# A change to a kernel

A Trainium2 kernel in Tile. Each change is traced through the code before it is run; then its result is given, and at the end why.

## The inputs

From the reference program:

~~~python
D_MODEL = 1024
BATCH = 1
SEQ = 1024
DEPTH = 1
GRID_W = 64
N_HEADS = 8
HEAD_DIM = 64
ATTN_WIDTH = N_HEADS * HEAD_DIM
CONV_WIDTH = D_MODEL // 2
CONV_K = 3
WIN_ROWS_MAX = 8
WIN_COLS = 16
Q_COL_BLOCK = 16
KEY_COL_SPAN = 32
D_FF = 4 * D_MODEL
EPS = 1e-6
NEG_INF = -1e30
PROJ_SPLITS = [ATTN_WIDTH, ATTN_WIDTH, ATTN_WIDTH, CONV_WIDTH, CONV_WIDTH, CONV_WIDTH, D_MODEL]
PROJ_WIDTH = 3 * ATTN_WIDTH + 3 * CONV_WIDTH + 2 * D_MODEL
kernel_name = "hybrid_natten2d_shortconv_gated_encoder"
_drawn_inputs = setup_inputs
def setup_inputs(seed: int = 0) -> dict:
    key = jax.random.key(seed)
    ks = jax.random.split(key, 16)
    f32 = jnp.float32
    def nrm(k, shape, scale):
        return jax.random.normal(k, shape, f32) * scale
    return {
        "x": nrm(ks[0], (BATCH, SEQ, D_MODEL), 1.0),
        "norm1_g": 1.0 + nrm(ks[1], (DEPTH, D_MODEL), 0.02),
        "w_in": nrm(ks[2], (DEPTH, D_MODEL, PROJ_WIDTH), D_MODEL ** -0.5),
        "q_norm_g": 1.0 + nrm(ks[3], (DEPTH, HEAD_DIM), 0.02),
        "k_norm_g": 1.0 + nrm(ks[4], (DEPTH, HEAD_DIM), 0.02),
        "rpb": nrm(ks[5], (DEPTH, N_HEADS, 2 * WIN_ROWS_MAX - 1, 2 * WIN_COLS - 1), 0.5),
        "conv_w": nrm(ks[6], (DEPTH, CONV_K, CONV_WIDTH), CONV_K ** -0.5),
        "w_attn_branch": nrm(ks[7], (DEPTH, ATTN_WIDTH, D_MODEL), ATTN_WIDTH ** -0.5),
        "w_conv_branch": nrm(ks[8], (DEPTH, CONV_WIDTH, D_MODEL), CONV_WIDTH ** -0.5),
        "w_o": nrm(ks[9], (DEPTH, D_MODEL, D_MODEL), D_MODEL ** -0.5),
        "norm2_g": 1.0 + nrm(ks[10], (DEPTH, D_MODEL), 0.02),
        "w_mlp_in": nrm(ks[11], (DEPTH, D_MODEL, D_FF), D_MODEL ** -0.5),
        "w_mlp_out": nrm(ks[12], (DEPTH, D_FF, D_MODEL), D_FF ** -0.5),
    }
def setup_inputs(seed=0):
    import zlib
    import numpy as np
    out = dict(_drawn_inputs(seed))
    spreads = {}
    factors = {'norm1_g': 2.842, 'q_norm_g': 22.906, 'k_norm_g': 28.354, 'norm2_g': 12.19, 'rpb': 34.065}
    for name, (base, spread) in spreads.items():
        noise = np.random.default_rng([zlib.crc32(name.encode()), seed]).standard_normal(out[name].shape)
        drawn = base * np.exp(spread * noise) if base else spread * noise
        out[name] = __import__('jax').numpy.asarray(drawn.astype(out[name].dtype))
    for name, factor in factors.items():
        out[name] = (out[name] * factor).astype(out[name].dtype)
    return out
~~~

## The kernel

This version passes the check below.

~~~python
from contextlib import ExitStack
from itertools import islice
import numpy as np
import concourse.bass as bass
import concourse.tile as tile
from concourse import mybir
from concourse.bass_isa import ReduceOp
from concourse._compat import with_exitstack
F32 = mybir.dt.float32
F16 = mybir.dt.float16
I32 = mybir.dt.int32
AF = mybir.ActivationFunctionType
OP = mybir.AluOpType
AX = mybir.AxisListType.X
D = 1024
S = 1024
H = 8
HD = 64
FF = 4096
EPS = 1e-6
NEG = -1e30
EXP = 0x7F800000
@with_exitstack
def encoder_block(ctx: ExitStack, tc: tile.TileContext, x, g1, w_in, gq, gk, rel, masks, conv_w,
                  w_a, w_b, w_o, g2, w_1, w_2, out):
    nc = tc.nc
    V, A, G, T, SP = nc.vector, nc.scalar, nc.gpsimd, nc.tensor, nc.sync
    base = ctx.enter_context(tc.tile_pool(name="base", bufs=1))
    rawp = ctx.enter_context(tc.tile_pool(name="rawp", bufs=5))
    wsp = ctx.enter_context(tc.tile_pool(name="wsp", bufs=2))
    psum = ctx.enter_context(tc.tile_pool(name="psum", bufs=2, space=bass.MemoryType.PSUM))
    ctx.enter_context(tc.manual_schedule())
    def bank(tag):
        return psum.tile([128, 512], F32, name="ps_" + tag, tag=tag)
    def bank16(tag):
        return psum.tile([128, 1024], F16, name="ps16_" + tag, tag=tag)
    ring, rc = ["d", "s", "o", "t"], [0]
    def anybank():
        rc[0] += 1
        return bank(ring[rc[0] % 4])
    sc = base.tile([128, 512], F32, name="sc")
    sci = sc.bitcast(I32)
    area = {"keep": [0, 0, 128], "prep": [128, 128, 224], "tmp": [224, 224, 512]}
    def cols_of(kind, n):
        a = area[kind]
        if a[1] + n > a[2]:
            assert kind != "keep"
            a[1] = a[0]
        a[1] += n
        return slice(a[1] - n, a[1])
    def keep(n=1):
        return cols_of("keep", n)
    def tmp(n=1):
        return cols_of("tmp", n)
    def at(c, i, n=1):
        return slice(c.start + i, c.start + i + n)
    def mul(a, b, out=None):
        out = out or tmp(a.stop - a.start)
        V.tensor_tensor(sc[:, out], sc[:, a], sc[:, b], op=OP.mult)
        return out
    def pow2(mx, top, s, inv, floor=True):
        if floor:
            V.tensor_scalar(sc[:, mx], sc[:, mx], 1e-30, None, op0=OP.max)
            yield
        V.tensor_scalar(sci[:, inv], sci[:, mx], EXP, None, op0=OP.bitwise_and)
        yield
        V.tensor_scalar(sci[:, s], sci[:, inv], -1.0, float((254 + top) << 23), op0=OP.mult, op1=OP.add)
        V.tensor_scalar(sci[:, inv], sci[:, inv], 1.0, float(-top * (1 << 23)), op0=OP.mult, op1=OP.add)
        yield
    fg, bg = [], []
    def advance(g):
        try:
            next(g)
            return True
        except StopIteration:
            return False
    def step(n=1):
        for _ in range(n):
            for g in list(fg):
                if not advance(g):
                    fg.remove(g)
    def tick(n=1):
        for _ in range(n):
            while bg and not advance(bg[0]):
                bg.pop(0)
    def drain():
        while fg:
            step()
    def flush():
        while bg:
            tick()
            step()
    late = []
    def unit(mms, post=None, steps=0, ticks=0):
        for ps, l, r, a, b in mms:
            T.matmul(ps, l, r, start=a, stop=b)
        settle()
        if post:
            late.append(post)
        for i in range(max(steps, ticks)):
            if i < steps:
                step()
            if i < ticks:
                tick()
    def settle():
        while late:
            late.pop(0)()
    wpool = {"ws": wsp}
    loads, loaded, done, vhome = [], [0], [0], []
    def load_upto(n):
        while loaded[0] < min(n, len(loads)):
            ch, p = loads[loaded[0]]
            loaded[0] += 1
            t = rawp.tile([128, 1024], F32, name="raw")
            k, w = ch.widths[p]
            for o, n1, src in ch.srcs[p]:
                SP.dma_start(t[:, :k * w].rearrange("p (k w) -> p k w", k=k)[:, :, o:o + n1], src)
            ch.raw.append(t)
    class Chunk:
        def __init__(self, srcs, widths, tag="ws", rows=None, half=None):
            self.srcs, self.tag, self.rows, self.widths = srcs, tag, rows, widths
            self.raw, self.ready, self.half = [], rows is None, half
        def prep(self):
            n = len(self.widths)
            nk = sum(k for k, _ in self.widths)
            rm, a, b, s = (cols_of("prep", i) for i in (nk, 1, 1, 1))
            self.inv = keep()
            o = 0
            for p, (k, w) in enumerate(self.widths):
                V.tensor_reduce(sc[:, at(rm, o, k)], self.raw[p][:, :k * w].rearrange("p (k w) -> p k w", k=k),
                                axis=AX, op=OP.max, apply_absolute_value=True)
                o += k
                yield
            if self.rows is not None:
                while not self.ready:
                    yield
                mul(rm, self.rows, rm)
                yield
            V.tensor_reduce(sc[:, a], sc[:, rm], axis=AX, op=OP.max)
            G.partition_all_reduce(sc[:, b], sc[:, a], 128, ReduceOp.max)
            yield
            yield from pow2(b, 14, s, self.inv)
            if self.rows is not None:
                V.tensor_scalar(sc[:, rm], sc[:, self.rows], sc[:, s], None, op0=OP.mult)
                yield
            tot = sum(k * w for k, w in self.widths)
            if self.half is not None:
                if not self.half:
                    vhome.append(wsp.tile([128, 2, 2, tot], F16, name="w16_v", tag="ws"))
                self.parts = vhome[0][:, self.half]
            else:
                self.parts = wpool[self.tag].tile([128, 2, tot], F16, name="w16_" + self.tag, tag=self.tag)
            f = o = 0
            todo = []
            for p, (k, w) in enumerate(self.widths):
                if self.rows is None:
                    todo.append((p, [(0, k * w, s.start)], f))
                else:
                    todo.append((p, [(i * w, w, rm.start + o + i) for i in range(k)], f))
                f += k * w
                o += k
            prev = None
            for it in todo + [None]:
                if prev:
                    p, parts, f = prev
                    for o, m, c in parts:
                        V.scalar_tensor_tensor(self.parts[:, 1, f + o:f + o + m], self.raw[p][:, o:o + m],
                                               sc[:, c:c + 1], self.parts[:, 0, f + o:f + o + m],
                                               op0=OP.mult, op1=OP.subtract)
                    done[0] += 1
                    load_upto(done[0] + 5)
                if it:
                    p, parts, f = it
                    for o, m, c in parts:
                        A.activation(self.parts[:, 0, f + o:f + o + m], self.raw[p][:, o:o + m], AF.Copy,
                                     scale=sc[:, c:c + 1])
                prev = it
                yield
    def push(*chunks):
        for ch in chunks:
            bg.append(ch.prep())
    def tiles_of(w):
        return w.rearrange("(k p) c -> p k c", p=128)
    win, wo, wa, wb, w1, w2 = (tiles_of(w) for w in (w_in, w_o, w_a, w_b, w_1, w_2))
    def cols(w, cs, kp=2):
        srcs = []
        for p in range(8 // kp):
            o, l = 0, []
            for c, n in cs:
                l.append((o, n, w[:, kp * p:kp * p + kp, c:c + n]))
                o += n
            srcs.append(l)
        return srcs, [(kp, sum(n for _, n in cs))] * (8 // kp)
    rowsA, rowsB, rowsM = keep(4), keep(4), keep(8)
    rowsH = [keep(4) for _ in range(8)]
    cV = [Chunk(*cols(win, [(1024 + 256 * j, 256)], 4), half=j) for j in range(2)]
    cQ, cK = (Chunk(*cols(win, [(c, 512)])) for c in (0, 512))
    cConv = [Chunk(*cols(win, [(2048 + 128 * j, 128), (2560 + 128 * j, 128), (1536 + 128 * j, 128)]))
             for j in range(4)]
    cG = [Chunk(*cols(win, [(3072 + 256 * j, 256), (4096 + 256 * j, 256)])) for j in range(4)]
    cA = [Chunk([[(0, 256, wa[:, :, 256 * j:256 * j + 256])]], [(4, 256)], "wa", rowsA) for j in range(4)]
    cB = [Chunk([[(0, 256, wb[:, :, 256 * j:256 * j + 256])]], [(4, 256)], "wb", rowsB) for j in range(4)]
    cO = [Chunk(*cols(wo, [(512 * j, 512)]), rows=rowsM) for j in range(2)]
    c1 = [Chunk(*cols(w1, [(512 * j, 512)])) for j in range(8)]
    c2 = [Chunk([[(0, 1024, w2[:, 4 * j + k:4 * j + k + 1, :])] for k in range(4)], [(1, 1024)] * 4,
                rows=rowsH[j]) for j in range(8)]
    order = cV + [cQ, cK] + cConv
    for j in range(4):
        order += [cG[j], cA[j], cB[j]]
    order += cO + [c1[0], c1[1], c2[0]]
    for j in range(2, 8):
        order += [c1[j], c2[j - 1]]
    order += [c2[7]]
    for ch in order:
        for p in range(len(ch.widths)):
            loads.append((ch, p))
    pqk, pln = ExitStack(), ExitStack()
    wqk = pqk.enter_context(tc.tile_pool(name="pqk", bufs=2, side="right"))
    w1p = pln.enter_context(tc.tile_pool(name="pln", bufs=2, side="right"))
    xt = {}
    def load_x(b):
        xt[b] = w1p.tile([128, D], F32, name="xt", bufs=3)
        SP.dma_start(xt[b], x[b * 128:(b + 1) * 128, :])
    def bcast(dst, src, n):
        SP.dma_start(dst, bass.AP(tensor=src.tensor, offset=src.offset, ap=[[0, 128], [1, n]]))
    gt = w1p.tile([128, D], F32, name="gt", bufs=1)
    gqk = base.tile([128, 2, HD], F32, name="gqk")
    cw = base.tile([128, 4, 3], F32, name="cw")
    mk = base.tile([128, 2, 384], F32, name="mk")
    load_x(0)
    bcast(gt, g1, D)
    load_upto(2)
    load_x(1)
    load_upto(4)
    load_x(2)
    bcast(gqk[:, 0], gq, HD)
    bcast(gqk[:, 1], gk, HD)
    load_upto(5)
    SP.dma_start(cw, conv_w)
    SP.dma_start(mk, masks)
    idi = base.tile([128, 128], I32, name="idi")
    ident = base.tile([128, 128], F16, name="ident")
    G.iota(idi, pattern=[[1, 128]], base=0, channel_multiplier=-1)
    V.tensor_scalar(ident, idi, 0.0, None, op0=OP.is_equal)
    UT = base.tile([128, 2, 8, S], F16, name="uT", tag="U")
    QD = base.tile([128, 4, 2, 2, S], F16, name="qD", tag="Q")
    KD = base.tile([128, 8, S], F16, name="kD", tag="K")
    VT = base.tile([128, 8, 2, 512], F16, name="vT", tag="V")
    def gain(g, top, s, inv):
        m = tmp()
        V.tensor_reduce(sc[:, m], g, axis=AX, op=OP.max, apply_absolute_value=True)
        yield
        V.tensor_scalar(sc[:, m], sc[:, m], 2.0 ** -20, None, op0=OP.max)
        yield
        yield from pow2(m, top, s, inv, floor=False)
    def rstd(ss, n, y):
        k = ss.stop - ss.start
        v, q = tmp(k), tmp(k)
        V.tensor_scalar(sc[:, v], sc[:, ss], 1.0 / n, EPS, op0=OP.mult, op1=OP.add)
        A.activation(sc[:, q], sc[:, v], AF.Sqrt)
        yield
        V.reciprocal(sc[:, y], sc[:, q])
        yield
        V.scalar_tensor_tensor(sc[:, q], sc[:, y], -0.5, sc[:, y], op0=OP.mult, op1=OP.mult)
        yield
        mul(q, v, q)
        yield
        V.scalar_tensor_tensor(sc[:, y], sc[:, q], 1.5, sc[:, y], op0=OP.add, op1=OP.mult)
        yield
    def ln_vec(pool, xin, g, s, res, eng):
        us = pool.tile([128, D], F32, name="us")
        ss, y = tmp(), tmp()
        A.activation(us, xin, AF.Square, accum_out=sc[:, ss])
        yield
        yield from rstd(ss, D, y)
        mul(y, s, y)
        yield
        V.scalar_tensor_tensor(us, xin, sc[:, y], g, op0=OP.mult, op1=OP.mult)
        u16 = pool.tile([128, 2, D], F16, name="u16")
        A.activation(u16[:, 0], us, AF.Copy)
        yield
        eng.tensor_tensor(u16[:, 1], us, u16[:, 0], op=OP.subtract)
        res.append(u16)
    def ln_trans(u16, b, dst):
        for s in range(2):
            pt = bank16("t")
            for k in range(8):
                T.transpose(pt[:, k * 128:(k + 1) * 128], u16[:, s, k * 128:(k + 1) * 128], ident)
            o = dst[:, s, :, b * 128:(b + 1) * 128]
            i = pt.rearrange("p (k t) -> p k t", k=8)
            if s == 0:
                A.activation(o, i, AF.Copy)
            else:
                V.tensor_copy(o, i)
    PASSES = ((0, 0), (0, 1), (1, 0))
    def group(ps, pairs):
        return [(ps, l, r, i == 0, i == len(pairs) - 1) for i, (l, r) in enumerate(pairs)]
    def tok_mms(ps, act, b, ch, nk, w, c, n=512):
        return group(ps, [(act(sa, k)[:, b * 128:(b + 1) * 128], ch.parts[:, sw, k * w + c:k * w + c + n])
                          for k in range(nk) for sa, sw in PASSES])
    def ch_mms(ps, act, half, ch, nk, w, c):
        return group(ps, [(ch.parts[:, sw, k * w + c:k * w + c + 128], act(sa, k)[:, half * 512:half * 512 + 512])
                          for k in range(nk) for sw, sa in PASSES])
    actU = lambda s, k: UT[:, s, k]
    su, isu = keep(), keep()
    sgq, isgq, sgk, isgk = (keep() for _ in range(4))
    u16 = [[] for _ in range(8)]
    fg.append(gain(gt, 9, su, isu))
    fg.append(ln_vec(w1p, xt[0], gt, su, u16[0], G))
    step(5)
    push(cV[0])
    while fg:
        step(1)
        tick(1)
    fg.append(ln_vec(w1p, xt[1], gt, su, u16[1], G))
    ln_trans(u16[0][0], 0, UT)
    while bg:
        tick()
        step()
    drain()
    load_x(3)
    push(cV[1])
    fg.append(gain(gqk[:, 0], 11, sgq, isgq))
    fg.append(gain(gqk[:, 1], 11, sgk, isgk))
    def v_unit(b, j, steps, ticks):
        ps = bank("ds"[j])
        def post():
            hi, lo = (VT[:, b, s, 256 * j:256 * j + 256] for s in range(2))
            A.activation(hi, ps[:, :256], AF.Copy, scale=2.0 ** -20)
            V.scalar_tensor_tensor(lo, ps[:, :256], 2.0 ** -20, hi, op0=OP.mult, op1=OP.subtract)
        unit(tok_mms(ps[:, :256], actU, b, cV[j], 8, 256, 0, 256), post, steps, ticks)
    for b in range(8):
        if b + 2 < 8:
            fg.append(ln_vec(w1p, xt[b + 2], gt, su, u16[b + 2], G))
        v_unit(b, 0, 5, 4)
        if b == 1:
            flush()
            push(cQ)
            v_unit(0, 1, 2, 1)
        if b + 1 < 8:
            while not u16[b + 1]:
                step()
            ln_trans(u16[b + 1][0], b + 1, UT)
        if b >= 1:
            v_unit(b, 1, 5, 2)
        if b + 4 < 8:
            load_x(b + 4)
    drain()
    flush()
    pln.close()
    base2 = ctx.enter_context(tc.tile_pool(name="base2", bufs=1))
    BT = base2.tile([128, 2, 4, S], F16, name="bT", tag="B")
    pbias = ExitStack()
    wbias = pbias.enter_context(tc.tile_pool(name="pbias", bufs=2))
    cpos, cneg, cinv = keep(), keep(), keep()
    mul(isgq, isgk, cpos)
    mul(sgq, sgk, cinv)
    V.tensor_scalar(sc[:, cneg], sc[:, cpos], -0.125, None, op0=OP.mult)
    V.tensor_scalar(sc[:, cpos], sc[:, cpos], 0.125, None, op0=OP.mult)
    V.tensor_scalar(sc[:, cinv], sc[:, cinv], 8.0, None, op0=OP.mult)
    def bias_load(p):
        t = wbias.tile([128, 2, 3, 128], F32, name="bias")
        for r in range(16):
            o = (15 - r) * 8
            SP.dma_start(t[8 * r:8 * r + 8], rel[:, 2 * p:2 * p + 2, :, o:o + 128])
        m = wbias.tile([128, 2, 384], F32, name="biasm")
        return t, m
    def bias_make(t, m, e):
        te = t[:, e].rearrange("p b k -> p (b k)")
        V.scalar_tensor_tensor(te, te, sc[:, cinv], mk[:, 0], op0=OP.mult, op1=OP.add)
        G.tensor_tensor(m[:, e], te, mk[:, 1], op=OP.add)
    bias = {0: bias_load(0)}
    def qk_vec(ps, inv, g, sg, kind, res):
        qs = wqk.tile([128, 512], F32, name="qs", bufs=2)
        sq = wqk.tile([128, 512], F32, name="sq", bufs=1)
        A.activation(qs, ps, AF.Copy, scale=sc[:, inv])
        A.activation(sq, qs, AF.Square)
        yield
        ss, y = tmp(8), tmp(8)
        V.tensor_reduce(sc[:, ss], sq.rearrange("p (h d) -> p h d", h=8), axis=AX, op=OP.add)
        yield
        yield from rstd(ss, HD, y)
        V.tensor_scalar(sc[:, y], sc[:, y], sc[:, sg], None, op0=OP.mult)
        yield
        q3 = qs.rearrange("p (h d) -> p h d", h=8)
        V.tensor_tensor(q3, q3, sc[:, y][:, :, None].to_broadcast([128, 8, HD]), op=OP.mult)
        yield
        V.tensor_tensor(q3, q3, g[:, None, :].to_broadcast([128, 8, HD]), op=OP.mult)
        if kind == "q":
            t = wqk.tile([128, 2, 8, HD], F16, name="q16")
            hi, lo = t[:, 0], t[:, 1]
        else:
            t = wqk.tile([128, 8, 2, HD], F16, name="k16")
            hi, lo = t[:, :, 0], t[:, :, 1]
        A.activation(hi, q3, AF.Copy)
        yield
        V.tensor_tensor(lo, q3, hi, op=OP.subtract)
        res.append(t)
    def q_trans(t, b):
        pt = bank16("t")
        p4 = pt.rearrange("p (a s t) -> p a s t", a=4, s=2)
        for a in range(4):
            for s in range(2):
                T.transpose(p4[:, a, s], t[:, s, 2 * a:2 * a + 2].rearrange("p h d -> p (h d)"), ident)
        tok = slice(b * 128, (b + 1) * 128)
        def post():
            A.activation(QD[0:64, :, 0, :, tok], p4[0:64], AF.Copy)
            V.tensor_copy(QD[64:128, :, 1, :, tok], p4[64:128])
        late.append(post)
    def k_trans(t, b):
        pt = bank16("t")
        for h in range(8):
            T.transpose(pt[:, h * 128:(h + 1) * 128], t[:, h].rearrange("p s d -> p (s d)"), ident)
        late.append(lambda: A.activation(KD[:, :, b * 128:(b + 1) * 128],
                                         pt.rearrange("p (h t) -> p h t", h=8), AF.Copy))
    def dup():
        for a in range(4):
            A.dma_start(QD[64:128, a, 0], QD[0:64, a, 0])
            A.dma_start(QD[0:64, a, 1], QD[64:128, a, 1])
    q16 = {}
    todo = [("q", b) for b in range(8)] + [("k", b) for b in range(8)]
    def finish_qk(n):
        kind, b = todo[n]
        while not q16[n]:
            step()
        (q_trans if kind == "q" else k_trans)(q16.pop(n)[0], b)
    iqk = {}
    for n, (kind, b) in enumerate(todo):
        ch = cQ if kind == "q" else cK
        if b == 0:
            iqk[kind] = mul(isu, ch.inv, keep())
            push(cK if kind == "q" else cConv[0])
        ps = bank("do"[n % 2])
        q16[n] = []
        def post(ps=ps, kind=kind, n=n):
            fg.append(qk_vec(ps, iqk[kind], gqk[:, 0 if kind == "q" else 1], sgq if kind == "q" else sgk,
                             kind, q16[n]))
        unit(tok_mms(ps, actU, b, ch, 8, 512, 0), post, 6, 3)
        if n >= 3:
            finish_qk(n - 3)
        if n == 11:
            dup()
        if n in (5, 6):
            bias_make(*bias[0], n - 5)
        if b == 7:
            flush()
    settle()
    conv_ready = {}
    def conv_start(j):
        ch = cConv[j]
        ch.iv = mul(isu, ch.inv, keep())
        ch.cwj = cols_of("prep", 3)
        V.tensor_scalar(sc[:, ch.cwj], cw[:, j], sc[:, ch.iv], None, op0=OP.mult)
    conv_start(0)
    first = [bank("o"), bank("o")]
    for half in range(2):
        unit(ch_mms(first[half], actU, half, cConv[0], 8, 384, 0), None, 8, 0)
        finish_qk(13 + half)
    while not q16[15]:
        step()
    settle()
    finish_qk(15)
    settle()
    drain()
    pqk.close()
    p2 = ExitStack()
    w2p = p2.enter_context(tc.tile_pool(name="p2", bufs=2))
    def perm(t, half=None):
        v = t.rearrange("p (r b c) -> p b r c", r=16, b=8)
        return v if half is None else v[:, 4 * half:4 * half + 4]
    def conv_post(j, g, half, ps, d):
        ch = cConv[j]
        p3 = ps.rearrange("p (b r c) -> p b r c", b=4, r=16)
        if g == 0:
            if half == 0:
                d["z"] = w2p.tile([128, S + 2], F32, name="z", bufs=1)
                G.memset(d["z"][:, 0:1], 0.0)
                G.memset(d["z"][:, S + 1:S + 2], 0.0)
            A.activation(perm(d["z"][:, 1:S + 1], half), p3, AF.Copy, scale=sc[:, ch.iv])
            return
        if g == 1:
            zn = perm(d["z"][:, 1:S + 1], half)
            V.tensor_tensor(zn, p3, zn, op=OP.mult)
            if half == 1:
                yield
                z, c = d["z"], ch.cwj
                cv = d["cv"] = w2p.tile([128, S], F32, name="cv", bufs=1)
                A.activation(cv, z[:, 0:S], AF.Copy, scale=sc[:, at(c, 0)])
                yield
                V.scalar_tensor_tensor(cv, z[:, 1:S + 1], sc[:, at(c, 1)], cv, op0=OP.mult, op1=OP.add)
                yield
                V.scalar_tensor_tensor(cv, z[:, 2:S + 2], sc[:, at(c, 2)], cv, op0=OP.mult, op1=OP.add)
                yield
            return
        cv = d["cv"]
        V.tensor_tensor(perm(cv, half), p3, perm(cv, half), op=OP.mult)
        if half == 1:
            conv_tail.append(conv_split(j, cv))
    def conv_split(j, cv):
        ch = cConv[j]
        m, s, inv = tmp(), tmp(), tmp()
        V.tensor_reduce(sc[:, m], cv, axis=AX, op=OP.max, apply_absolute_value=True)
        yield
        yield from pow2(m, 14, s, inv)
        mul(inv, ch.iv, at(rowsB, j))
        V.tensor_scalar(cv, cv, sc[:, s], None, op0=OP.mult)
        yield
        bh, bl = (BT[:, w, j].rearrange("p (b r c) -> p b r c", b=8, r=16) for w in range(2))
        A.activation(bh, perm(cv), AF.Copy)
        yield
        V.tensor_tensor(bl, perm(cv), bh, op=OP.subtract)
    def conv_mms(j, skip=None):
        d = {}
        for g in range(3):
            for half in range(2):
                if skip and g == 0:
                    ps = skip[half]
                else:
                    ps = bank("d")
                    yield from ch_mms(ps, actU, half, cConv[j], 8, 384, 128 * g)
                conv_q.append(conv_post(j, g, half, ps, d))
    conv_q, conv_live, conv_tail = [], [], []
    def conv_step(n):
        for _ in range(n):
            while conv_live and not advance(conv_live[0]):
                conv_live.pop(0)
            if conv_tail and not advance(conv_tail[0]):
                conv_tail.pop(0)
    steps = [(p, i, e) for p in range(4) for i in range(8) for e in range(2)]
    N = len(steps)
    st, obank = {}, {}
    def rng(i):
        lo, hi = max(i - 1, 0), min(i + 1, 7)
        return lo, hi - lo + 1
    def at_qk(s):
        p, i, e = steps[s]
        lo, nb = rng(i)
        ps = bank("s")
        for w in range(2):
            T.matmul(ps[:, :nb * 128], QD[:, p, e, w, i * 128:(i + 1) * 128],
                     KD[:, 2 * p + e, lo * 128:(lo + nb) * 128], start=w == 0, stop=w == 1)
        st[s] = {"ps": ps, "n": nb * 128}
    def at_max(s):
        p, i, e = steps[s]
        d = st[s]
        t, m = bias[p]
        if 0 < i < 7:
            bm = m[:, e]
        else:
            bm = (t[:, e, 1:3] if i == 0 else t[:, e, 0:2]).rearrange("p b k -> p (b k)")
        z = d["z"] = w2p.tile([128, 384], F32, name="sz", bufs=4)
        d["mx"] = tmp()
        V.tensor_tensor_reduce(z[:, :d["n"]], d["ps"][:, :d["n"]], bm, 1.0, -3.0e38, OP.add, OP.max,
                               accum_out=sc[:, d["mx"]])
    def at_exp(s):
        d = st[s]
        nm = tmp()
        d["sm"] = tmp()
        V.tensor_scalar(sc[:, nm], sc[:, d["mx"]], sc[:, cneg], None, op0=OP.mult)
        z = d["z"][:, :d["n"]]
        A.activation(z, z, AF.Exp, scale=sc[:, cpos], bias=sc[:, nm], accum_out=sc[:, d["sm"]])
    def at_recip(s):
        d = st[s]
        d["r"] = tmp()
        V.reciprocal(sc[:, d["r"]], sc[:, d["sm"]])
    def at_hi(s):
        d = st[s]
        n = d["n"]
        V.tensor_scalar(sc[:, d["r"]], sc[:, d["r"]], 2.0 ** 14, None, op0=OP.mult)
        d["P"] = w2p.tile([128, 2, 384], F16, name="P16", bufs=3)
        A.activation(d["P"][:, 0, :n], d["z"][:, :n], AF.Copy, scale=sc[:, d["r"]])
    def at_lo(s):
        d = st[s]
        n, P = d["n"], d["P"]
        V.scalar_tensor_tensor(P[:, 1, :n], d["z"][:, :n], sc[:, d["r"]], P[:, 0, :n],
                               op0=OP.mult, op1=OP.subtract)
    def at_trans(s):
        d = st[s]
        nb = d["n"] // 128
        pt = d["pt"] = bank16("t")
        for w in range(2):
            for k in range(nb):
                o = (w * nb + k) * 128
                T.transpose(pt[:, o:o + 128], d["P"][:, w, k * 128:(k + 1) * 128], ident)
    def at_evac(s):
        d = st[s]
        nb = d["n"] // 128
        PT = d["PT"] = w2p.tile([128, 2, 3, 128], F16, name="PT", bufs=4)
        A.activation(PT[:, :, :nb].rearrange("p s k t -> p s (k t)"),
                     d["pt"][:, :2 * nb * 128].rearrange("p (s k) -> p s k", s=2), AF.Copy)
    def at_pv(s):
        p, i, _ = steps[s]
        lo, nb = rng(i)
        if i % 4 == 0:
            obank[p] = bank("o")
        O = obank[p]
        seq = [(k, sp, sv) for k in range(nb) for sp, sv in PASSES]
        for n, (k, sp, sv) in enumerate(seq):
            for e in range(2):
                hd = (2 * p + e) * HD
                T.matmul(O[64 * e:64 * e + 64, (i % 4) * 128:(i % 4 + 1) * 128],
                         VT[:, lo + k, sv, hd:hd + HD], st[s + e]["PT"][:, sp, k],
                         start=n == 0, stop=n == len(seq) - 1)
        for e in range(2):
            del st[s + e]
    def at_out(s):
        p, i, _ = steps[s]
        if i % 4 == 3:
            O = obank[p]
            half = slice((i // 4) * 512, (i // 4 + 1) * 512)
            hi, lo_ = QD[:, p, 0, 0, half], QD[:, p, 0, 1, half]
            A.activation(hi, O, AF.Copy, scale=2.0 ** -14)
            V.scalar_tensor_tensor(lo_, O, 2.0 ** -14, hi, op0=OP.mult, op1=OP.subtract)
    conv = conv_mms(0, first)
    PER = {0: 6}
    def emit(g, n):
        for ps, l, r, a, b in islice(g, n):
            T.matmul(ps, l, r, start=a, stop=b)
    for k in range(N + 9):
        p, w = min(k // 16, 3), k % 16
        if k < N and w == 0:
            if p:
                emit(conv, 1000)
                flush()
                conv_start(p)
                conv = conv_mms(p)
            push(cConv[p + 1] if p < 3 else cG[0])
        if k < N and p < 3 and w == 3:
            bias[p + 1] = bias_load(p + 1)
        if k < N and p < 3 and w in (9, 11):
            bias_make(*bias[p + 1], (w - 9) // 2)
        ok = lambda d: 0 <= k - d < N
        if ok(0):
            at_qk(k)
        emit(conv, PER.get(p, 9) // 2 + 1)
        if ok(2):
            at_recip(k - 2)
        if ok(3):
            at_lo(k - 3)
        if ok(5):
            at_evac(k - 5)
        if ok(2):
            at_hi(k - 2)
        if ok(1):
            at_max(k - 1)
        conv_step(1)
        conv_live.extend(conv_q)
        conv_q.clear()
        tick(1)
        if ok(1):
            at_exp(k - 1)
        tick(1)
        if ok(4):
            at_trans(k - 4)
        emit(conv, PER.get(p, 9) // 2)
        if k % 2 == 1 and ok(7):
            at_pv(k - 7)
        if k % 2 == 0 and ok(8):
            at_out(k - 8)
    emit(conv, 1000)
    conv_live.extend(conv_q)
    while conv_live or conv_tail:
        conv_step(1)
    flush()
    for k in range(4):
        V.tensor_scalar(sc[:, at(rowsA, k)], sc[:, cV[k // 2].inv], sc[:, isu], 2.0 ** 20, op0=OP.mult, op1=OP.mult)
    for ch in cA + cB:
        ch.ready = True
    p2.close()
    pbias.close()
    p3 = ExitStack()
    wpool["wa"] = wpool["wb"] = p3.enter_context(tc.tile_pool(name="wab", bufs=2))
    w3p = p3.enter_context(tc.tile_pool(name="p3", bufs=2))
    M = (base.tile([128, 8, S], F16, name="mH", tag="K"), base.tile([128, 8, S], F16, name="mL", tag="V"))
    push(cA[0], cB[0])
    actA = lambda s, k: QD[:, k, 0, s]
    actB = lambda s, k: BT[:, s, k]
    invG = {}
    def m_split(n, m, s):
        A.activation(M[0][:, n], m, AF.Copy, scale=sc[:, s])
        yield
        V.scalar_tensor_tensor(M[1][:, n], m, sc[:, s], M[0][:, n], op0=OP.mult, op1=OP.subtract)
    def m_done(n, m):
        mx, s = tmp(), tmp()
        V.tensor_reduce(sc[:, mx], m, axis=AX, op=OP.max, apply_absolute_value=True)
        yield
        yield from pow2(mx, 14, s, at(rowsM, n))
        yield from m_split(n, m, s)
    def gate_units(n, sg, post):
        j, cc = n // 2, (n % 2) * 128
        for g in range(2):
            for half in range(2):
                ps = anybank()
                def fin(ps=ps, g=g, half=half):
                    t = sg[g, half] = w3p.tile([128, 512], F32, name=f"sg{g}")
                    A.activation(t, ps, AF.Sigmoid, scale=sc[:, invG[j]])
                    post(g, half, t)
                unit(ch_mms(ps, actU, half, cG[j], 8, 512, 256 * g + cc), fin, 3, 3)
    def branch_units(n, post):
        j, cc = n // 2, (n % 2) * 128
        for g, act, ch in ((0, actA, cA[j]), (1, actB, cB[j])):
            for half in range(2):
                ps = anybank()
                unit(ch_mms(ps, act, half, ch, 4, 256, cc),
                     lambda ps=ps, g=g, half=half, ch=ch: post(g, half, ps, sc[:, ch.inv]), 2, 1)
    for n in range(8):
        j = n // 2
        if n % 2 == 0:
            if n:
                flush()
            invG[j] = mul(isu, cG[j].inv, keep())
        if n % 2 == 0 and 0 < n < 6 or n == 1:
            push(cG[j + 1], cA[j + 1], cB[j + 1])
        sg, y, mt = {}, {}, []
        def add(half, t, sg=sg, mt=mt):
            if not mt:
                mt.append(w3p.tile([128, S], F32, name="m", bufs=1))
            m = mt[0]
            V.tensor_tensor(m[:, half * 512:half * 512 + 512], sg[0, half], t, op=OP.add)
        if n < 7:
            gate_units(n, sg, lambda g, half, t: None)
            if n == 0:
                flush()
            def post(g, half, ps, iv, sg=sg, add=add):
                t = sg[g, half]
                V.scalar_tensor_tensor(t, ps, iv, t, op0=OP.mult, op1=OP.mult)
                if g == 1:
                    add(half, t)
            branch_units(n, post)
            late.append(lambda n=n, mt=mt: fg.append(m_done(n, mt[0])))
        else:
            flush()
            push(cO[0])
            tick(4)
            def post(g, half, ps, iv, y=y):
                y[g, half] = w3p.tile([128, 512], F32, name=f"y{g}")
                A.activation(y[g, half], ps, AF.Copy, scale=iv)
            branch_units(n, post)
            X1 = base.tile([128, 8, D], F32, name="x1", tag="Q")
            for b in range(8):
                SP.dma_start(X1[:, b], x[b * 128:(b + 1) * 128, :])
            settle()
            drain()
            s7 = tmp()
            def bound():
                mm, m2, mx = tmp(4), tmp(2), tmp()
                for g in range(2):
                    for half in range(2):
                        V.tensor_reduce(sc[:, at(mm, 2 * half + g)], y[g, half], axis=AX, op=OP.max,
                                        apply_absolute_value=True)
                yield
                V.tensor_tensor(sc[:, m2], sc[:, mm.start:mm.start + 4:2], sc[:, mm.start + 1:mm.start + 4:2],
                                op=OP.add)
                V.tensor_reduce(sc[:, mx], sc[:, m2], axis=AX, op=OP.max)
                yield from pow2(mx, 14, s7, at(rowsM, 7))
                for ch in cO:
                    ch.ready = True
            fg.append(bound())
            def post7(g, half, t, add=add):
                V.tensor_tensor(t, t, y[g, half], op=OP.mult)
                if g == 1:
                    add(half, t)
            gate_units(n, sg, post7)
            settle()
            fg.append(m_split(n, mt[0], s7))
    drain()
    flush()
    p3.close()
    p4 = ExitStack()
    w4p = p4.enter_context(tc.tile_pool(name="p4", bufs=2))
    g2t = w4p.tile([128, D], F32, name="g2t", bufs=1)
    bcast(g2t, g2, D)
    su2, isu2 = keep(), keep()
    fg.append(gain(g2t, 9, su2, isu2))
    U2 = base.tile([128, 2, 8, S], F16, name="u2T", tag="U")
    actM = lambda s, k: M[s][:, k]
    actU2 = lambda s, k: U2[:, s, k]
    push(cO[1])
    v16 = [[] for _ in range(8)]
    def proj(b, half, post=None):
        ps = anybank()
        def fin():
            o = X1[:, b, 512 * half:512 * half + 512]
            V.scalar_tensor_tensor(o, ps, sc[:, cO[half].inv], o, op0=OP.mult, op1=OP.add)
            if half:
                fg.append(ln_vec(w4p, X1[:, b], g2t, su2, v16[b], V))
        unit(tok_mms(ps, actM, b, cO[half], 8, 512, 0), fin, 6, 3)
    def trans2(b):
        while not v16[b]:
            step()
        ln_trans(v16[b][0], b, U2)
    for b in range(8):
        proj(b, 0)
    flush()
    push(c1[0])
    for b in range(8):
        proj(b, 1)
        if b >= 3:
            trans2(b - 3)
    flush()
    settle()
    Ht = {}
    def h_done(c, n, hh, r, mx, cc):
        s, inv, s2 = tmp(), tmp(), tmp()
        V.tensor_tensor(sc[:, at(mx, 0)], sc[:, at(mx, 0)], sc[:, at(mx, 1)], op=OP.max)
        yield
        yield from pow2(at(mx, 0), 6, s, inv)
        A.activation(hh[:, 0, n], r, AF.Square, scale=sc[:, s])
        mul(s, s, s2)
        mul(cc, inv, inv)
        yield
        mul(inv, inv, at(rowsH[c], n))
        V.scalar_tensor_tensor(r, r, sc[:, s2], r, op0=OP.mult, op1=OP.mult)
        yield
        V.tensor_tensor(hh[:, 1, n], r, hh[:, 0, n], op=OP.subtract)
    def mlp_in(c):
        ch = c1[c]
        cc = mul(isu2, ch.inv, keep())
        hh = (base if c % 3 < 2 else base2).tile([128, 2, 4, S], F16, name="hT", tag=("K", "V", "B")[c % 3])
        Ht[c] = hh
        for q in range(2):
            ns = (2 * q, 2 * q + 1)
            r = {}
            mx = {n: tmp(2) for n in ns}
            for half in range(2):
                for n in ns:
                    ps = anybank()
                    def post(n=n, half=half, ps=ps, r=r, mx=mx):
                        if not half:
                            r[n] = w4p.tile([128, S], F32, name="r", bufs=4)
                        V.tensor_scalar(r[n][:, half * 512:half * 512 + 512], ps, 0.0, None, op0=OP.max, op1=OP.max,
                                        accum_out=sc[:, at(mx[n], half)])
                        if half:
                            fg.append(h_done(c, n, hh, r[n], mx[n], cc))
                    unit(ch_mms(ps, actU2, half, ch, 8, 512, 128 * n), post, 5, 3)
                    if c == 0 and q == 0 and half == 0:
                        trans2(5 + n)
                        if n == 1:
                            trans2(7)
    def mlp_out(c, last=False):
        ch = c2[c]
        hh = Ht.pop(c)
        actH = lambda s, k: hh[:, s, k]
        for b in range(8):
            for half in range(2):
                ps = anybank()
                def post(b=b, half=half, ps=ps):
                    o = X1[:, b, half * 512:half * 512 + 512]
                    V.scalar_tensor_tensor(o, ps, sc[:, ch.inv], o, op0=OP.mult, op1=OP.add)
                    if last:
                        SP.dma_start(out[b * 128:(b + 1) * 128, half * 512:half * 512 + 512], o)
                unit(tok_mms(ps, actH, b, ch, 4, 1024, 512 * half), post, 2, 2)
    def finished(c):
        settle()
        drain()
        c2[c].ready = True
    push(c1[1])
    mlp_in(0)
    flush()
    for c in range(1, 8):
        finished(c - 1)
        push(c2[c - 1])
        mlp_in(c)
        flush()
        if c == 7:
            finished(7)
        push(c1[c + 1] if c < 7 else c2[7])
        mlp_out(c - 1)
        flush()
    mlp_out(7, True)
    settle()
    p4.close()
def _masks():
    r = np.arange(16)[:, None, None, None, None]
    c = np.arange(8)[None, :, None, None, None]
    bb = np.arange(3)[None, None, :, None, None]
    kr = np.arange(16)[None, None, None, :, None]
    kc = np.arange(8)[None, None, None, None, :]
    start = np.clip(r - 4, 0, 8)
    row = (kr >= start) & (kr < start + 8)
    rel = 8 * bb + kc - c
    colm = (rel >= 0) & (rel <= 15)
    full = (16, 8, 3, 16, 8)
    row, colm = (np.broadcast_to(a, full).reshape(128, 384) for a in (row, colm))
    return np.stack([np.where(a, 0.0, NEG) for a in (row, colm)], 1).astype(np.float32)
def kernel(x, norm1_g, w_in, q_norm_g, k_norm_g, rpb, conv_w, w_attn_branch, w_conv_branch, w_o,
           norm2_g, w_mlp_in, w_mlp_out):
    import concourse.bacc as bacc
    from concourse.bass_utils import run_bass_kernel_spmd
    a = {k: np.asarray(v) for k, v in dict(
        x=x, g1=norm1_g, w_in=w_in, gq=q_norm_g, gk=k_norm_g, conv_w=conv_w, w_a=w_attn_branch,
        w_b=w_conv_branch, w_o=w_o, g2=norm2_g, w_1=w_mlp_in, w_2=w_mlp_out).items()}
    x0 = a["x"][0]
    arrays = {"x": x0.reshape(16, 8, 8, D).transpose(1, 0, 2, 3).reshape(S, D)}
    for k in ("g1", "w_in", "gq", "gk"):
        arrays[k] = a[k][0]
    pad = np.zeros((H, 31, 31), np.float32)
    pad[:, 8:23] = np.asarray(rpb)[0]
    rel = np.empty((8, H, 3, 31, 8), np.float32)
    for c in range(8):
        for bb in range(3):
            o = 8 * bb - c + 7
            rel[c, :, bb] = pad[:, :, o:o + 8]
    arrays["rel"] = rel.reshape(8, H, 3, 248)
    arrays["masks"] = _masks()
    arrays["conv_w"] = a["conv_w"][0].reshape(3, 4, 128).transpose(2, 1, 0)
    for k in ("w_a", "w_b", "w_o", "g2", "w_1", "w_2"):
        arrays[k] = a[k][0]
    arrays = {"in_" + k: np.ascontiguousarray(v) for k, v in arrays.items()}
    nc = bacc.Bacc("TRN2", target_bir_lowering=False, num_devices=1)
    args = [nc.dram_tensor(k, v.shape, mybir.dt.from_np(v.dtype), kind="ExternalInput").ap()
            for k, v in arrays.items()]
    args.append(nc.dram_tensor("out_y", (S, D), F32, kind="ExternalOutput").ap())
    with tile.TileContext(nc) as tc:
        encoder_block(tc, *args)
    r = run_bass_kernel_spmd(nc, [arrays], core_ids=[0])
    y = r.results[0]["out_y"].reshape(8, 16, 8, D).transpose(1, 0, 2, 3)
    return np.ascontiguousarray(y).reshape(1, S, D)
~~~

## The check

Each version is built for the chip and then run in the instruction-level simulator with its race detector on. The run must end, and the outputs must be finite and agree with the reference within bounds. A version can fail by a data race, a semaphore race, a deadlock, NaN or inf, wrong values, a read of memory that it has not written, or a refusal by the build. The simulator fills memory that was never written with NaN and refuses most reads of bytes that still belong to an earlier tile. Tile gives a tile its slot at its first write; tiles of one tag take their slots in the order in which the code first writes them, while other ready work may be reordered; a deadlock over slots is found when the kernel is built. The race detector takes semaphore waits and drains, with what follows from them, as order. Queue order serves between TensorE's matmuls and transposes, except in the row-tile case below; on another engine it does not order a compute instruction's write after an earlier compute instruction's read, whatever the distance. It also counts as data races, when nothing orders them, two engines on one PSUM bank and 32-partition quadrant, reads included; two matmuls from different row tiles of one tiling mode into one bank and quadrant; and two Pool instructions in which different Q7 cores both read or both write the same 16 partitions, the cores being counted from each operand's start partition. A wait on an engine's compute instruction covers its earlier compute instructions. Most reads of SBUF or PSUM bytes last written under another tensor's name are refused, padding included.

## Change 1, to the kernel above

~~~diff
--- before.py
+++ after.py
@@ -20,9 +20,24 @@
 EPS = 1e-6
 NEG = -1e30
 EXP = 0x7F800000
+def plan():
+    def block(w, groups, per=2, tiles=8, first=0):
+        return [(w, first + k, per, groups) for k in range(0, tiles, per)]
+    p = [(("V", j), block("w_in", [(1024 + 256 * j, 256)], 4)) for j in range(2)]
+    p += [(("Q", 0), block("w_in", [(0, 512)])), (("K", 0), block("w_in", [(512, 512)]))]
+    p += [(("C", j), block("w_in", [(c + 128 * j, 128) for c in (2048, 2560, 1536)])) for j in range(4)]
+    for j in range(4):
+        p.append((("G", j), block("w_in", [(3072 + 256 * j, 256), (4096 + 256 * j, 256)])))
+        p += [((k, j), block(w, [(256 * j, 256)], 4, 4)) for k, w in (("A", "w_a"), ("B", "w_b"))]
+    p += [(("O", j), block("w_o", [(512 * j, 512)])) for j in range(2)]
+    for j in range(9):
+        if j < 8:
+            p.append((("1", j), block("w_1", [(512 * j, 512)])))
+        if j > 0:
+            p.append((("2", j - 1), block("w_2", [(0, 1024)], 1, 4, 4 * (j - 1))))
+    return p
 @with_exitstack
-def encoder_block(ctx: ExitStack, tc: tile.TileContext, x, g1, w_in, gq, gk, rel, masks, conv_w,
-                  w_a, w_b, w_o, g2, w_1, w_2, out):
+def encoder_block(ctx: ExitStack, tc: tile.TileContext, x, weights, g1, gq, gk, rel, masks, conv_w, g2, out):
     nc = tc.nc
     V, A, G, T, SP = nc.vector, nc.scalar, nc.gpsimd, nc.tensor, nc.sync
     base = ctx.enter_context(tc.tile_pool(name="base", bufs=1))
@@ -109,16 +124,15 @@
     loads, loaded, done, vhome = [], [0], [0], []
     def load_upto(n):
         while loaded[0] < min(n, len(loads)):
-            ch, p = loads[loaded[0]]
+            ch, p, o = loads[loaded[0]]
             loaded[0] += 1
             t = rawp.tile([128, 1024], F32, name="raw")
-            k, w = ch.widths[p]
-            for o, n1, src in ch.srcs[p]:
-                SP.dma_start(t[:, :k * w].rearrange("p (k w) -> p k w", k=k)[:, :, o:o + n1], src)
+            n = ch.widths[p][0] * ch.widths[p][1]
+            SP.dma_start(t[:, :n], bass.AP(tensor=weights.tensor, offset=weights.offset + o, ap=[[n, 128], [1, n]]))
             ch.raw.append(t)
     class Chunk:
-        def __init__(self, srcs, widths, tag="ws", rows=None, half=None):
-            self.srcs, self.tag, self.rows, self.widths = srcs, tag, rows, widths
+        def __init__(self, widths, tag="ws", rows=None, half=None):
+            self.tag, self.rows, self.widths = tag, rows, widths
             self.raw, self.ready, self.half = [], rows is None, half
         def prep(self):
             n = len(self.widths)
@@ -179,41 +193,21 @@
     def push(*chunks):
         for ch in chunks:
             bg.append(ch.prep())
-    def tiles_of(w):
-        return w.rearrange("(k p) c -> p k c", p=128)
-    win, wo, wa, wb, w1, w2 = (tiles_of(w) for w in (w_in, w_o, w_a, w_b, w_1, w_2))
-    def cols(w, cs, kp=2):
-        srcs = []
-        for p in range(8 // kp):
-            o, l = 0, []
-            for c, n in cs:
-                l.append((o, n, w[:, kp * p:kp * p + kp, c:c + n]))
-                o += n
-            srcs.append(l)
-        return srcs, [(kp, sum(n for _, n in cs))] * (8 // kp)
     rowsA, rowsB, rowsM = keep(4), keep(4), keep(8)
     rowsH = [keep(4) for _ in range(8)]
-    cV = [Chunk(*cols(win, [(1024 + 256 * j, 256)], 4), half=j) for j in range(2)]
-    cQ, cK = (Chunk(*cols(win, [(c, 512)])) for c in (0, 512))
-    cConv = [Chunk(*cols(win, [(2048 + 128 * j, 128), (2560 + 128 * j, 128), (1536 + 128 * j, 128)]))
-             for j in range(4)]
-    cG = [Chunk(*cols(win, [(3072 + 256 * j, 256), (4096 + 256 * j, 256)])) for j in range(4)]
-    cA = [Chunk([[(0, 256, wa[:, :, 256 * j:256 * j + 256])]], [(4, 256)], "wa", rowsA) for j in range(4)]
-    cB = [Chunk([[(0, 256, wb[:, :, 256 * j:256 * j + 256])]], [(4, 256)], "wb", rowsB) for j in range(4)]
-    cO = [Chunk(*cols(wo, [(512 * j, 512)]), rows=rowsM) for j in range(2)]
-    c1 = [Chunk(*cols(w1, [(512 * j, 512)])) for j in range(8)]
-    c2 = [Chunk([[(0, 1024, w2[:, 4 * j + k:4 * j + k + 1, :])] for k in range(4)], [(1, 1024)] * 4,
-                rows=rowsH[j]) for j in range(8)]
-    order = cV + [cQ, cK] + cConv
-    for j in range(4):
-        order += [cG[j], cA[j], cB[j]]
-    order += cO + [c1[0], c1[1], c2[0]]
-    for j in range(2, 8):
-        order += [c1[j], c2[j - 1]]
-    order += [c2[7]]
-    for ch in order:
-        for p in range(len(ch.widths)):
-            loads.append((ch, p))
+    rows = {"A": lambda j: rowsA, "B": lambda j: rowsB, "O": lambda j: rowsM, "2": lambda j: rowsH[j]}
+    chunks, offset = {}, 0
+    for (kind, j), pieces in plan():
+        ch = chunks[kind, j] = Chunk([(nk, sum(n for _, n in cs)) for _, _, nk, cs in pieces],
+                                     {"A": "wa", "B": "wb"}.get(kind, "ws"),
+                                     rows[kind](j) if kind in rows else None, j if kind == "V" else None)
+        for p, (k, w) in enumerate(ch.widths):
+            loads.append((ch, p, offset))
+            offset += 128 * k * w
+    cV, cConv, cG, cA, cB, cO, c1, c2 = ([chunks[k, j] for j in range(n)] for k, n in
+                                         (("V", 2), ("C", 4), ("G", 4), ("A", 4), ("B", 4), ("O", 2), ("1", 8),
+                                          ("2", 8)))
+    cQ, cK = chunks["Q", 0], chunks["K", 0]
     pqk, pln = ExitStack(), ExitStack()
     wqk = pqk.enter_context(tc.tile_pool(name="pqk", bufs=2, side="right"))
     w1p = pln.enter_context(tc.tile_pool(name="pln", bufs=2, side="right"))
@@ -415,8 +409,8 @@
                                          pt.rearrange("p (h t) -> p h t", h=8), AF.Copy))
     def dup():
         for a in range(4):
-            A.dma_start(QD[64:128, a, 0], QD[0:64, a, 0])
-            A.dma_start(QD[0:64, a, 1], QD[64:128, a, 1])
+            SP.dma_start(QD[64:128, a, 0], QD[0:64, a, 0])
+            SP.dma_start(QD[0:64, a, 1], QD[64:128, a, 1])
     q16 = {}
     todo = [("q", b) for b in range(8)] + [("k", b) for b in range(8)]
     def finish_qk(n):
@@ -892,7 +886,10 @@
         w_b=w_conv_branch, w_o=w_o, g2=norm2_g, w_1=w_mlp_in, w_2=w_mlp_out).items()}
     x0 = a["x"][0]
     arrays = {"x": x0.reshape(16, 8, 8, D).transpose(1, 0, 2, 3).reshape(S, D)}
-    for k in ("g1", "w_in", "gq", "gk"):
+    arrays["weights"] = np.concatenate([
+        np.concatenate([a[w][0][128 * k0:128 * (k0 + nk), c:c + n].reshape(nk, 128, n) for c, n in cs], 2)
+        .transpose(1, 0, 2).reshape(-1) for _, pieces in plan() for w, k0, nk, cs in pieces])
+    for k in ("g1", "gq", "gk", "g2"):
         arrays[k] = a[k][0]
     pad = np.zeros((H, 31, 31), np.float32)
     pad[:, 8:23] = np.asarray(rpb)[0]
@@ -904,15 +901,13 @@
     arrays["rel"] = rel.reshape(8, H, 3, 248)
     arrays["masks"] = _masks()
     arrays["conv_w"] = a["conv_w"][0].reshape(3, 4, 128).transpose(2, 1, 0)
-    for k in ("w_a", "w_b", "w_o", "g2", "w_1", "w_2"):
-        arrays[k] = a[k][0]
     arrays = {"in_" + k: np.ascontiguousarray(v) for k, v in arrays.items()}
     nc = bacc.Bacc("TRN2", target_bir_lowering=False, num_devices=1)
-    args = [nc.dram_tensor(k, v.shape, mybir.dt.from_np(v.dtype), kind="ExternalInput").ap()
-            for k, v in arrays.items()]
-    args.append(nc.dram_tensor("out_y", (S, D), F32, kind="ExternalOutput").ap())
+    args = {k[3:]: nc.dram_tensor(k, v.shape, mybir.dt.from_np(v.dtype), kind="ExternalInput").ap()
+            for k, v in arrays.items()}
+    args["out"] = nc.dram_tensor("out_y", (S, D), F32, kind="ExternalOutput").ap()
     with tile.TileContext(nc) as tc:
-        encoder_block(tc, *args)
+        encoder_block(tc, **args)
     r = run_bass_kernel_spmd(nc, [arrays], core_ids=[0])
     y = r.results[0]["out_y"].reshape(8, 16, 8, D).transpose(1, 0, 2, 3)
     return np.ascontiguousarray(y).reshape(1, S, D)
~~~

### Trace

1. The hunks in order.
 - `plan()` is new: an ordered list of chunks with their pieces `(w, first tile, per, groups)`.
 - The signature drops six weight tensors for one `weights`.
 - `load_upto` issues one flat DMA per piece into tag `raw` (pool `rawp`, bufs=5), and introduces a local `n`.
 - `Chunk` loses `srcs`.
 - Chunk construction and `loads` are rebuilt with element offsets.
 - `dup()` moves eight DMAs on QD from `A` to `SP`.
 - The host packs `weights`, adds `g2` to the short list, and passes the arguments by keyword.

2. Is the chunk order in `plan()` the old one? V0, V1, Q, K, C0..C3, then G, A, B for j=0..3, then O0, O1. The last loop gives j=0: 1.0; j=1: 1.1, 2.0; j=2: 1.2, 2.1; j=7: 1.7, 2.6; j=8: 2.7. The old list was c1[0], c1[1], c2[0], then c1[j], c2[j-1], then c2[7]. Both agree. Piece counts are V 4, Q 4, K 4, C 16, G 16, A 4, B 4, O 8, 1 32, 2 32, which is 124 loads.

3. Widths. V has per=4 and 8 tiles: two pieces (4, 256). Q has four pieces (2, 512). C has three groups of 128: four pieces (2, 384), columns 2048, 2560, 1536 as before. A has tiles=4, per=4: one piece (4, 256). Chunk 2.j has `first=4*(j-1)` evaluated with the loop's j one higher, so 2.7 takes tiles 28..31, each (1, 1024). All match the removed definitions.

4. Does the packed layout match the DMA? The host takes rows 128*k0 to 128*(k0+nk), reshapes to (nk, 128, n), joins groups on axis 2, transposes to (128, nk, W) and flattens. Partition p therefore owns nk*W contiguous elements, and the AP is `[[n, 128], [1, n]]` with n = nk*W. `offset += 128 * k * w` advances by the same size: V0 piece 0 at 0, piece 1 at 131072. The host's order and the device's order come from the same `plan()`. Values are right.

5. Keyword arguments: `k[3:]` strips `in_`, leaving x, weights, g1, gq, gk, g2, rel, masks, conv_w, and `out` is added. These are exactly the signature's names. The rows map gives rowsA, rowsB, rowsM and rowsH[j], and `half` is j only for V. Closed.

6. `load_upto(n)` by hand. Its loop is `while loaded[0] < min(n, len(loads))`, and its body now holds `n = ch.widths[p][0] * ch.widths[p][1]`. The parameter bounding the loop is the same local name.
 First call, `load_upto(2)`: test 0 < min(2, 124), enter. loaded becomes 1 and the raw tile of V0 piece 0 is written, with n = 4*256 = 1024. Next test: 1 < min(1024, 124) = 124, so it enters. Piece 2 would end a correct call, but the test is 2 < 124.
 A middle trip, a conv piece: n = 2*384 = 768, still above 124. Last trip: loaded = 124, test 124 < 124, leave. The smallest n is 768, so nothing stops it earlier. One call emits all 124 raw loads.

7. What does that do to the slots? Tag `raw` has 5. Tiles 0..4 take them. Tile 5 is first written by an SP DMA emitted in the same call. Its slot must come from tile 0, whose readers are the `V.tensor_reduce`, the `A.activation` and the `scalar_tensor_tensor` of `cV[0].prep()`. None of these is emitted before `push(cV[0])`, long after. Previously `done[0] += 1; load_upto(done[0] + 5)` emitted load 5 only after the last reader of tile 0. That gate no longer acts.

8. Could later work free the slot while DMA 5 waits? The kernel runs under `tc.manual_schedule()`. If the written order is kept on each queue, the SP queue holds raw 0..123, then `load_x(1)`, `load_x(2)`, gqk, cw, mk. V0 needs only raw 0 and 1, `xt[0]` and `gt`, both issued before the call, so its first consumption could begin.
 Then comes `fg.append(ln_vec(w1p, xt[1], gt, ...))`. Its `A.activation(us, xin, AF.Square, ...)` reads `xt[1]`, whose DMA sits behind raw 123. The raw tiles of Q, K and the rest are read by ACT and VectorE instructions written after that Square. `cV[1]` is pushed only after `step()` has emitted the work on xt[1], so raw 2 and 3 cannot be released, and the DMAs of raw 7 and 8 cannot go. SP waits for V1's readers, ACT waits for xt[1], and xt[1] waits on SP: a cycle, even if slot waits on later-written releases are allowed. If slots are granted strictly in written order, the cycle already closes at tile 5.

9. Does reordering rescue it? Only a scheduler that lifts `load_x(1)` past raw 5 and all its successors would. With such freedom the raws would be consumed in their load order and the values would be right. What `manual_schedule` permits is not printed in full. Its name, and the passing code's hand-placed gate on `done[0] + 5`, point to the written order.

10. `dup()` on SP. At n=11 the `unit` call settles q_trans(7)'s `post`, which was queued at n=10, so every QD write that the DMAs read is emitted before them. The DMAs read partitions 0:64 and write 64:128, or the reverse, in different `e` planes, so no DMA overlaps its own source. Tile generates the waits. SBUF to SBUF is legal from SP, which like ACT is a hardware-descriptor queue per the Trainium skill's DMA page. It adds no fault.

11. Are the flat DMAs within limits? The destination is `t[:, :n]` with n of 768 or 1024 on 128 partitions, and the source is contiguous per partition. The Trainium skill's DMA page caps a hardware queue at 65,535 descriptors per engine; a few rows per engine is far below. No new SBUF tile is added.

12. Weighing. Packing, offsets, names and the dup move hold. The reused name `n` makes the first `load_upto` emit 124 loads into 5 slots before any reader, and in written order this cannot progress. The forecast is a deadlock over the `raw` slots, found at build. The remaining chance of a pass is a scheduler that lets ready SP work overtake.

Verdict before the run: it deadlocks (chance of passing: 9 in 100).

### Result

The version deadlocked.

~~~text
DeadlockException: Deadlock detected!
Tile raw_93 (needed by I-94, InstDMACopy from kernel.py::131) is waiting for a slot of tag 'raw' (without tag= or offset=, a tile's tag is its name) of pool 'rawp' (bufs=5); all of that tag's slots are held by raw_83, raw_85, raw_87, raw_89, raw_91.
If the tiles on a line above must be live at the same time, raise bufs= for their tag or give some of them another tag.
  line 909, in kernel: with tile.TileContext(nc) as tc:
~~~

## Trying a fix

Steps 6 and 7 found it: raw_93, the sixth raw tile, needs a slot while raw_83 to raw_91 hold all five of bufs=5. I-94 is the copy at line 131, emitted because the piece size overwrote the bound n. The size needs its own name.

~~~diff
--- before.py
+++ after.py
@@ -128,6 +128,6 @@
             loaded[0] += 1
             t = rawp.tile([128, 1024], F32, name="raw")
-            n = ch.widths[p][0] * ch.widths[p][1]
-            SP.dma_start(t[:, :n], bass.AP(tensor=weights.tensor, offset=weights.offset + o, ap=[[n, 128], [1, n]]))
+            size = ch.widths[p][0] * ch.widths[p][1]
+            SP.dma_start(t[:, :size], bass.AP(tensor=weights.tensor, offset=weights.offset + o, ap=[[size, 128], [1, size]]))
             ch.raw.append(t)
     class Chunk:
~~~

With the bound intact, the opening calls emit 2, 4 and 5 loads, and each later load follows the last reader of the tile five places earlier, as in the passing kernel. The packed offsets, keyword arguments and chunk order agree with the removed code. The remaining risk is the eight copies of dup on SP, now reached for the first time; every QD write they read is emitted before them, so a pass is likely. Chance of passing: 91 in 100.

The patched version passed the check.

The run confirms the restored bound and shows no fault behind it, on the simulator only, since the patched version was not run on a chip. The patch cures the fault and gives up no part of the change. The forecast's "emit 2, 4 and 5 loads" is wrong: those are running totals, and the calls emit 2, 2 and 1. The copies of `dup` on `SP` were tested only together with the rest.

## Why change 1 failed

Tile gives a tile its slot at its first write, in the written order of the tag, and a deadlock over slots is found when the kernel is built. Before the change the loop body assigned nothing to `n`, so `load_upto(done[0] + 5)` placed the sixth load after the last reader of the first tile.

On a chip. The build stops while the instructions are being ordered, so no program exists and nothing reaches a chip.

The trace in hindsight. The forecast was right. Step 6 decided it by running the loop by hand, and step 7 turned that into a sixth tile with no reader of the first yet emitted. Step 8 offered two places for the stop, and the message shows the earlier one, the sixth tile. Step 8 places the cycle through `xt[1]` too late: only four ticks of `cV[0].prep()` come before `ln_vec` on `xt[1]` is appended, so the `A.activation` on raw 0 is written after the Square that reads `xt[1]`. If each queue keeps the written order, that cycle too closes at tile 5, and the message does not separate the two readings. Steps 8 and 9 left open what `manual_schedule` lets overtake; the result settles that no reordering rescued this build. In step 10 the words "in different `e` planes" fit only the two copies of a pair: each copy's source and destination share one plane and are kept apart by their partitions, so its conclusion holds. The packing, the keyword arguments and `dup()` on `SP`, cleared in steps 2 to 5 and 10, also stand in the patched version, which passed.

To carry over. When a rewritten loop body gains a local, check that its name is not the parameter or bound that the loop condition reads again; where that bound paces first writes into a fixed number of slots, run the first call by hand and count the tiles emitted before any reader.
